# A change to a kernel

A Trainium2 kernel in raw Bass. Each change is traced through the code before it is run; then its result is given, and at the end why.

## The inputs

From the reference program:

~~~python
D_MODEL = 1024
BATCH = 1
SEQ = 256
DEPTH = 2
N_MIXERS = 2
N_REC_LAYERS = (DEPTH + 1) // 2
N_ATT_LAYERS = DEPTH // 2
EPS = 1e-6
D_RNN = D_MODEL
RG_BLOCKS = 4
RG_BW = D_RNN // RG_BLOCKS
CONV_W = 4
RG_C = 8.0
H_ATT = 16
D_QK = 64
D_V = 64
D_LAT = 128
H_IDX = 8
D_IDX = 64
TOPK_MAX = 256
Q_BLOCK = 128
ATT_SCALE = D_QK ** -0.5
IDX_W_SCALE = (H_IDX ** -0.5) * (D_IDX ** -0.5)
ATT_IN_SPLITS = [H_ATT * D_QK,
                 H_ATT * D_QK + D_LAT,
                 H_ATT * D_QK + D_LAT + H_IDX * D_IDX,
                 H_ATT * D_QK + D_LAT + H_IDX * D_IDX + D_IDX]
ATT_IN_DIM = ATT_IN_SPLITS[-1] + H_IDX
NUM_BUCKETS = 32
MAX_DISTANCE = 128
MAX_EXACT = NUM_BUCKETS // 2
D_FF = 4 * D_MODEL
DEPTH_2 = 1
GRID_W = 64
CTX_LEN = 256
D_BRANCH = D_MODEL // 2
NA_HEAD_DIM = 64
NA_HEADS = D_BRANCH // NA_HEAD_DIM
WIN_ROWS = 8
WIN_COLS = 16
Q_COLS = 16
BAND_COLS = min(Q_COLS + WIN_COLS, GRID_W)
SHORT_CONV_W = 3
CONF_CONV_W = 31
N_BRANCH = 3
NEG_INF = -1e30
def setup_inputs(seed=0):
    out = dict(first_inputs(seed))
    for name, value in second_inputs(seed + 1).items():
        if name != "x":
            out[name + "_2"] = value
    return out
def setup_inputs(seed=0):
    import zlib
    import numpy as np
    out = dict(_drawn_inputs(seed))
    spreads = {}
    factors = {'rec_b_a': 8.0,
     'rec_b_x': 8.0,
     'att_kv_norm_g': 7.488,
     'ctx_2': 2.742,
     'q_norm_g_2': 8.0,
     'k_norm_g_2': 8.0,
     'rpb_2': 52.912,
     'conv_conf_b_2': 8.0,
     'ln_conf_g_2': 5.851,
     'ln_conf_b_2': 25.811}
    for name, (base, spread) in spreads.items():
        noise = np.random.default_rng([zlib.crc32(name.encode()), seed]).standard_normal(out[name].shape)
        drawn = base * np.exp(spread * noise) if base else spread * noise
        out[name] = __import__('jax').numpy.asarray(drawn.astype(out[name].dtype))
    for name, factor in factors.items():
        out[name] = (out[name] * factor).astype(out[name].dtype)
    return out
~~~

## The kernel

This version passes the check below. Parts that the changes do not touch are left out, as marked.

~~~python
from contextlib import ExitStack
import numpy as np
import concourse.bass as bass
from concourse import mybir
F32 = mybir.dt.float32
F32R = mybir.dt.float32r
ACT = mybir.ActivationFunctionType
ALU = mybir.AluOpType
P = 128
S = 256
D = 1024
DT = D // P
FF = 4 * D
FT = FF // P
EPS = 1e-6
# ... lines 16 to 37 left out
STAGES = [("xr", 4), ("w_ax0", 1), ("gate0", 1), ("w_ax1", 1), ("gate1", 3), ("rec_out", 4), ("up0", 16), ("down0", 16),
# ... lines 39 to 42 left out
U0 = {}
_u = 0
for _n, _c in STAGES:
    U0[_n] = _u
# ... lines 47 to 58 left out
COLS = [("g_mix0", 8), ("g_mlp0", 8), ("g_mix1", 8), ("g_mlp1", 8), ("g_final", 8), ("conv_w", 32), ("conv_b", 8),
# ... lines 60 to 70 left out
class Chain:
    def __init__(self, eng, sem):
        self.eng, self.sem, self.n = eng, sem, 0
    def __call__(self, ins):
        ins.then_inc(self.sem, 1)
        self.n += 1
        return self.n
    def wait(self, n=None):
        self.eng.wait_ge(self.sem, self.n if n is None else n)
# ... lines 80 to 96 left out
def build(nc, w, ada_w, x_in, ctx_in, cond_in, cols_in, wi_in, relb_in, rpb_in, c_ident, c_caus, c_oh, c_grp, c_grpT, c_col,
          rel_scratch, out):
    with ExitStack() as ctx:
        def sb(name, shape, dt=F32, scope=ctx):
            return scope.enter_context(nc.sbuf_tensor(name, shape, dt))
        def sem(name):
            return ctx.enter_context(nc.semaphore(name))
# ... lines 104 to 110 left out
        ones = sb("ones", [P, P])
        ident = sb("ident", [P, P])
        eps = sb("eps", [P, 1])
# ... lines 114 to 123 left out
        eps2 = sb("eps2", [P, 1])
# ... lines 125 to 187 left out
            V = sb("V", [P, QB, D], F32, room)
            csq = sb("csq", [P, S], F32, room)
            crt = sb("crt", [P, S], F32, room)
            cri = sb("cri", [P, S], F32, room)
            cn = sb("cn", [P, S], F32, room)
            cnh = sb("cnh", [P, S], F32R, room)
            cnl = sb("cnl", [P, S], F32R, room)
            wiw = sb("wiw", [P, DT, H_IDX], F32, room)
            wih = sb("wih", [P, DT, H_IDX], F32R, room)
            wil = sb("wil", [P, DT, H_IDX], F32R, room)
            wi = sb("wi", [P, QB, H_IDX], F32, room)
            rtok = sb("rtok", [P, QB], F32, room)
            caus = sb("caus", [P, P + S], F32, room)
            amask = sb("amask", [P, P + S], F32, room)
            rl = sb("rl", [P, 2, 512], F32, room)
            score = sb("score", [P, P + S], F32, room)
            m8 = sb("m8", [P, 8], F32, room)
            relB = sb("relB", [P, H1, S], F32, room)
            bm = sb("bm", [P, 2, 512], F32, room)
            lt = sb("lt", [P, 2, 512], F32, room)
            pt = sb("pt", [P, 3, 512], F32, room)
            pT = sb("pT", [P, 2, 512], F32, room)
            nm = sb("nm", [P, 2, 4], F32, room)
            den = sb("den", [P, 2, 4], F32, room)
            rden = sb("rden", [P, 2, 4], F32, room)
        bank = [ctx.enter_context(nc.psum_tensor(f"bank{i}", [P, 512], F32)) for i in range(8)]
        LOGIT = (bank[4], bank[5])
        TURN = bank[6]
        OUTB = bank[7]
        names = """x_loaded cols_loaded consts_loaded rel_loaded w_hi_ready w_lo_ready chunk_used bank_emptied
            act_bank_emptied ada_used ada_summed cond_loaded cond_ready ones_ready x_hi_ready x_lo_ready
            squares_summed sum_in_psum root_ready rstd_ready dve_chain act_chain pool_chain rel_psum rel_table
            rel_stored rel_bias_loaded mask_ready bias_ready bias2_ready k_full v_full kv_emptied gate_ready conv_ready conv_hi conv_lo rg_bank_read lam_parts lam_ready
            decay_ready a2_ready ixc_ready one_minus_a2 rg_scale y_ready y_hi y_lo h_hi h_square h_lo wi_loaded wi_hi wi_lo
            wi_psum c_square c_sum c_root c_normed c_hi c_lo dots_full dots_relu dots_used logits_full logits_read
            exp_ready probs_ready probs_turned turned_copied outs_full outs_hi outs_lo ctx_loaded ctx_scaled
            ctx_modulated ctx_hi ctx_lo h5_squares h5_sum h5_root h5_ready h5_hi h5_lo consts5_loaded qk_squared qk_sums
            qk_root qk_rstd qk_spread qk_normed logits2_full logits2_read exp2_ready probs2_ready probs2_turned
            turned2_copied outs2_full outs2_copied conf_in conf_conv conf_sum conf_centred conf_squared conf_var
            conf_root conf_normed conf_act cv_ready short_conv yb_ready ya_ready yc_ready ys_hi ys_lo merged_ready
            merged_hi merged_lo out_ready out_stored borders_ready borders5_ready""".split()
        S_ = {n: sem(n) for n in names}
        s_raw = [sem(f"raw_loaded{i}") for i in range(4)]
        s_adaw = [sem(f"ada_loaded{i}") for i in range(2)]
        s_bl = [sem(f"bias_loaded{i}") for i in range(2)]
        def col(name, i=0, n=1):
            return cols[:, C0[name] + i:C0[name] + i + n]
        def wide(ap, n=2):
            return ap.unsqueeze(1).to_broadcast([P, n, S])
        def two(b):
            return b[:, :].rearrange("p (a n) -> p a n", a=2)
        def x5(t):
            return (bb if t < BT else bc)[:, t % BT]
        block = ctx.enter_context(nc.Block())
        GROUPS = [(0, 4 * i, 4, e, P) for i in range(2) for e in range(2)] + \
                 [(1, 2 * i, 2, e, S) for i in range(4) for e in range(2)]
        NG = len(GROUPS)
        NG2 = 2 * H2
        YS = (8, 0, 4)
# ... lines 247 to 254 stand in the diff
                        sp.wait_ge(S_["w_lo_ready"], q * 8 + 2 * r + c - 3)
                    sp.dma_start(raw[:, (2 * r + c) % 4], w[q * 8 + 2 * r + c]).then_inc(s_raw[(2 * r + c) % 4], 16)
            quads(sp, 0, UNITS, load)
            for j in range(4):
                sp.wait_ge(S_["out_ready"], 2 * j + 2)
                sp.dma_start(out[:, 2 * j:2 * j + 2], x[:, 2 * j:2 * j + 2]).then_inc(S_["out_stored"], 16)
            sp.wait_ge(S_["out_stored"], 64)
        @block.gpsimd
# ... lines 263 to 268 stand in the diff
            pool.dma_start(cond[:], bass.AP(tensor=cond_in.tensor, offset=0, ap=[[0, P], [1, 2 * D]]))\
                .then_inc(S_["cond_loaded"], 16)
            def load_ada(i):
                if i >= 2:
                    pool.wait_ge(S_["ada_used"], i - 1)
                pool.dma_start(ada_raw[:, i % 2], ada_w[i]).then_inc(s_adaw[i % 2], 16)
            def load_ada_beside(q, r, u0):
                if isinstance(q, int):
                    n = q * 4 + r - u0
                    load_ada({0: 6, 1: 7, 14: 14, 15: 15}[n])
                elif r % 2:
                    q0, a = u0 // 4 + 1, r // 2
                    pool.wait_ge(S_["ada_used"], q * 2 + (8 + a - 2 * q0 - 1))
# ... lines 282 to 290 stand in the diff
                    pool.wait_ge(S_["sum_in_psum"], k)
                ch.link(G.memset(acc[:], 0.0))
            def add_squares(src, t, dst, last):
                ch.link(G.tensor_tensor(t, src, src, ALU.mult))
                ins = G.tensor_tensor(dst, dst, t, ALU.add)
                if last:
                    ins.then_inc(S_["squares_summed"], 1)
                else:
                    ch.link(ins)
            def squares_by_pair(src, k, ready, after=None):
                zero_acc(k)
                for j in range(4):
                    ready(j)
                    add_squares(src[:, 2 * j:2 * j + 2], sqt[:], acc[:], j == 3)
                    if after:
                        after(j)
            def squares_by_tile(k, f0, before=None, after=None):
                zero_acc(k)
                for m in range(DT):
                    if before:
                        before(m)
                    pool.wait_ge(S_["bank_emptied"], f0 + m + 1)
# ... lines 313 to 319 stand in the diff
            for h in range(2):
                for n in (2 * h, 2 * h + 1):
                    t2 = slice(2 * n, 2 * n + 2)
                    pool.wait_ge(S_["rg_bank_read"], 8 * h + 4 + 2 * (n % 2) + 2)
                    G.tensor_tensor(iu[:, t2], iu[:, t2], xc[:, t2], ALU.mult).then_inc(S_["ixc_ready"], 1)
                for n in (2 * h, 2 * h + 1):
                    t2 = slice(2 * n, 2 * n + 2)
                    pool.wait_ge(S_["decay_ready"], 2 * n + 2)
                    G.tensor_tensor(a2[:, t2], ra[:, t2], ra[:, t2], ALU.mult).then_inc(S_["a2_ready"], 1)
            squares_by_pair(x, 1, lambda j: pool.wait_ge(S_["bank_emptied"], F0["rec_out"] + j + 1),
                            after=lambda j: load_ada(2 + j))
            def mlp_squares(name):
                u0, f0 = U0["up" + name], F0["up" + name]
                def square(q, r):
                    pool.wait_ge(S_["bank_emptied"], q * 4 + (r + 1 - u0 + f0))
                    G.tensor_tensor(sqb[:, r % 2], tq[:, r % 2], tq[:, r % 2], ALU.mult).then_inc(S_["h_square"], 1)
                    if name == "0":
                        load_ada_beside(q, r, u0)
                quads(pool, u0, u0 + NUNITS["up" + name], square)
            mlp_squares("0")
            pool.wait_ge(S_["chunk_used"], 2 * U0["up0"])
            pool.dma_start(cx[:], ctx_in).then_inc(S_["ctx_loaded"], 16)
            squares_by_tile(2, F0["down0"], after=lambda m: [load_ada(i + 2) for i in ADA_DOWN[m] if i + 2 < ADA_M])
            pool.wait_ge(S_["rel_stored"], 16)
            pool.dma_start(wiw[:], wi_in).then_inc(S_["wi_loaded"], 16)
            pool.dma_start(caus[:], c_caus).then_inc(S_["wi_loaded"], 16)
            pool.dma_start(relB[:], bass.AP(tensor=rel_scratch.tensor, offset=P - 1,
                                            ap=[[H1 * RLEN - 1, P], [RLEN, H1], [1, S]])).then_inc(S_["rel_bias_loaded"], 16)
            pool.wait_ge(S_["bank_emptied"], F0["lat"] + 1)
            G.tensor_tensor(csq[:], ci[:, 0], ci[:, 0], ALU.mult).then_inc(S_["c_square"], 1)
            squares_by_pair(cx, 3, lambda j: pool.wait_ge(S_["ctx_loaded"], 16))
            pool.wait_ge(S_["rel_bias_loaded"], 16)
            for g in range(NG):
# ... lines 353 to 357 left out
                G.tensor_tensor(bm[:, g % 2].rearrange("p (h k) -> p h k", h=nh), relB[:, 2 * t0 + e:2 * (t0 + nh):2, S - nk:S],
                                am.unsqueeze(1).to_broadcast([P, nh, nk]), ALU.add).then_inc(S_["bias_ready"], 1)
            squares_by_pair(x, 4, lambda j: pool.wait_ge(S_["bank_emptied"], F0["att_out"] + j + 1))
            mlp_squares("1")
            def scale_ctx(m):
                if m == 0:
                    pool.wait_ge(S_["rstd_ready"], 4)
                G.tensor_tensor(cx[:, m], cx[:, m], rctx[:], ALU.mult).then_inc(S_["ctx_scaled"], 1)
# ... lines 366 to 379 left out
            def mask_bias(h):
                pool.wait_ge(s_bl[h % 2], 64 * (h // 2 + 1))
                G.tensor_tensor(bl[:, h % 2, :, 0:S], bl[:, h % 2, :, 0:S], wide(colm[:]), ALU.add)\
                    .then_inc(S_["bias2_ready"], 1)
            G.memset(bl[:, :, :, S:2 * S], 0.0).then_inc(S_["borders5_ready"], 1)
            load_bias(0)
            load_bias(1)
            G.memset(cvp[:, :, 0:1], 0.0).then_inc(S_["borders5_ready"], 1)
            G.memset(cvp[:, :, S + 1:S + 2], 0.0).then_inc(S_["borders5_ready"], 1)
            G.memset(up[:, :, 0:CC_W // 2], 0.0).then_inc(S_["borders5_ready"], 1)
            G.memset(up[:, :, S + CC_W // 2:], 0.0).then_inc(S_["borders5_ready"], 1)
            for i, (src, name) in enumerate(((kk[:, :, S:2 * S], "ck"), (kk[:, :, 0:S], "k"), (q2[:], "q2"))):
                pool.wait_ge(S_["bank_emptied"], F0[name] + 2)
                G.tensor_tensor(qsq[i][:], src, src, ALU.mult).then_inc(S_["qk_squared"], 1)
# ... lines 394 to 400 left out
            ch.link(G.tensor_tensor(bb[:], bb[:], bz[:], ALU.mult))
            pool.wait_ge(S_["short_conv"], BT)
            G.tensor_tensor(bb[:], bb[:], bc[:], ALU.mult).then_inc(S_["yb_ready"], 1)
            pool.wait_ge(S_["outs2_copied"], NG2)
            G.tensor_tensor(oT[:], oT[:], za[:], ALU.mult).then_inc(S_["ya_ready"], 1)
            pool.wait_ge(S_["conf_centred"], 1)
            G.tensor_tensor(ca[:], cu[:], cu[:], ALU.mult).then_inc(S_["conf_squared"], 1)
        @block.tensor
        def _(pe):
# ... lines 410 to 415 left out
            def chunk_ready(q, r, c):
                pe.wait_ge(S_["w_lo_ready"], q * 8 + 2 * r + c + 1)
            def emptied(n, s="bank_emptied"):
                if not (isinstance(n, int) and n < 2):
                    pe.wait_ge(S_[s], n - 1)
            def gemm(u0, n, f0, rhs, parity=None, banks=(0, 1), s="bank_emptied", first_wait=None, free=None):
                def unit(q, r):
                    par = (r - u0 + f0) % 2
                    b = bank[banks[par]]
                    if free is not None:
                        free(q * 4 + r - u0)
                    else:
                        emptied(q * 4 + (r - u0 + f0), s)
                    for c in range(2):
                        chunk_ready(q, r, c)
                        for k in range(DT):
                            if first_wait is not None and c == 0 and isinstance(q, int) and q * 4 + r == u0:
                                first_wait(k)
                            mm = acc3(b[:, c * S:(c + 1) * S], (2 * r + c) % 4, k * P, *rhs(k), k == 0, k == DT - 1)
                        mm.then_inc(S_["chunk_used"], 1)
                quads(pe, u0, u0 + n, unit)
            def stage(name, rhs, skip=0, n=None, **kw):
                n = NUNITS[name] - skip if n is None else n
                gemm(U0[name] + skip, n, F0[name] + skip, rhs, **kw)
            def xs(k):
                return xh[:, k], xl[:, k]
            def hcs(k):
                return hch[:, k], hcl[:, k]
            def square_sum(k):
                pe.wait_ge(S_["squares_summed"], k + 1)
                if k:
                    pe.wait_ge(S_["root_ready"], k)
                mmul(TURN[:, 0:S], ones[:], acc[:, 0], start=True, stop=False)
                mmul(TURN[:, 0:S], ones[:], acc[:, 1], start=False, stop=True).then_inc(S_["sum_in_psum"], 1)
            pe.wait_ge(S_["ones_ready"], 2)
            pe.wait_ge(S_["rel_loaded"], 32)
            mmul(bank[4][0:H1, 0:RLEN], relb[:], reloh[:], start=True, stop=True).then_inc(S_["rel_psum"], 1)
            stage("xr", xs, n=1, first_wait=lambda k: pe.wait_ge(S_["x_lo_ready"], k + 1))
            square_sum(0)
            stage("xr", xs, skip=1)
            pe.wait_ge(S_["rel_table"], 1)
            def block_gates(h):
                u = U0[f"w_ax{h}"]
                for i in range(2):
                    chunk_ready(0, 0, 2 * u + i)
                    for e in range(2):
                        blk, b = 2 * h + e, 2 * i + e
                        if h:
                            pe.wait_ge(S_["rg_bank_read"], 2 * b + 2)
                        if i == 0:
                            pe.wait_ge(S_["conv_lo"], blk + 1)
                        for m in range(2):
                            for k in range(2):
                                mm = acc3(bank[2 + b][:, m * S:(m + 1) * S], (2 * u + i) % 4, (e * 4 + m * 2 + k) * P,
                                          xch[:, 2 * blk + k], xcl[:, 2 * blk + k], k == 0, k == 1)
                    mm.then_inc(S_["chunk_used"], 1)
            block_gates(0)
            gemm(U0["gate0"], 1, F0["gate"], xs)
            block_gates(1)
            gemm(U0["gate1"], 3, F0["gate"] + 1, xs)
            stage("rec_out", lambda k: (xch[:, k], xcl[:, k]), first_wait=lambda k: pe.wait_ge(S_["y_lo"], k // 2 + 1))
            def mlp(name, i, ks):
                base = (8, 24)[i]
                stage("up" + name, xs, n=1, first_wait=lambda k: pe.wait_ge(S_["x_lo_ready"], base + k + 1))
                square_sum(ks)
                stage("up" + name, xs, skip=1)
                u0, f0 = U0["down" + name], F0["down" + name]
                def unit(q, r):
# ... lines 484 to 486 left out
                    if half == 0:
                        pe.wait_ge(S_["bank_emptied"], q * 2 + ((r - u0) // 2 + f0 - 1))
                    for c in range(2):
# ... lines 490 to 495 left out
                        mm.then_inc(S_["chunk_used"], 1)
# ... lines 497 to 510 left out
            for b in range(QB):
                mm = mmul(OUTB[:, 16 + b:17 + b], R[0:1, 0, b * P:(b + 1) * P], ones[0:1, 0:1], start=True, stop=True)
# ... lines 513 to 515 left out
            mmul(TURN[:, 0:S], ones[:], csq[:], start=True, stop=True).then_inc(S_["c_sum"], 1)
# ... lines 517 to 525 left out
            pe.wait_ge(S_["bank_emptied"], F0["lat"] + 3)
# ... lines 527 to 534 left out
            pe.wait_ge(S_["bank_emptied"], F0["q"] + 4)
# ... lines 536 to 540 left out
            mm.then_inc(S_["chunk_used"], 1)
# ... lines 542 to 554 left out
            mm.then_inc(S_["chunk_used"], 1)
# ... lines 556 to 583 left out
            pe.wait_ge(S_["consts_loaded"], 16)
# ... lines 585 to 600 left out
            mmul(OUTB[:, 0:S], ones[:], h5_acc, start=True, stop=True).then_inc(S_["h5_sum"], 1)
            square_sum(5)
            stage("ck", hcs, skip=1)
            def values(name, rh, rlo, unit):
                u, f0 = U0[name] + unit, F0[name]
                if unit == 0:
                    pe.wait_ge(S_["bank_emptied"], f0)
                for c in range(2):
# ... lines 609 to 619 left out
                    mm.then_inc(S_["chunk_used"], 1)
# ... lines 621 to 650 left out
            def outs2(g):
                h = g // 2
                pe.wait_ge(S_["turned2_copied"], g + 1)
                if g:
                    pe.wait_ge(S_["outs2_copied"], g)
# ... lines 656 to 658 left out
                mm.then_inc(S_["outs2_full"], 1)
            def attend(u):
# ... lines 661 to 663 left out
                if 3 <= g < NG2 + 3:
                    turn(pt2, 3, "probs2_ready", "turned2_copied", "probs2_turned", g - 3)
# ... lines 666 to 680 left out
            pe.wait_ge(S_["conf_conv"], 1)
            for t in range(BT):
                mm = mmul(TURN[:, 0:S], ones[:], cu[:, t], start=t == 0, stop=t == BT - 1)
            mm.then_inc(S_["conf_sum"], 1)
            for i in range(5, 7):
                gemm(U0["gates"] + i, 1, G0["gates"] + i, xs, banks=(2, 3), s="act_bank_emptied")
            pe.wait_ge(S_["conf_squared"], 1)
            for t in range(BT):
                mm = mmul(OUTB[:, 0:S], ones[:], ca[:, t], start=t == 0, stop=t == BT - 1)
            mm.then_inc(S_["conf_var"], 1)
            gemm(U0["gates"] + 7, 5, G0["gates"] + 7, xs, banks=(2, 3), s="act_bank_emptied")
            for i, name in enumerate(("out_a", "out_b", "out_c")):
                pe.wait_ge(S_["ys_lo"], i + 1)
                for j in range(4):
# ... lines 695 to 701 left out
                    mm.then_inc(S_["chunk_used"], 1)
            def free_out(j):
                if j < 2:
                    pe.wait_ge(S_["bank_emptied"], F0["w_o2"] + j - 1)
                else:
                    pe.wait_ge(S_["out_ready"], 2 * (j - 1))
            for j in range(4):
                gemm(U0["w_o2"] + j, 1, F0["w_o2"] + j, hcs, free=lambda _, j=j: free_out(j),
                     first_wait=(lambda k: pe.wait_ge(S_["merged_lo"], k // 2 + 1)) if j == 0 else None)
        @block.scalar
        def _(act):
            A = nc.scalar.activation
            ch = Chain(act, S_["act_chain"])
            def split(q, r):
                for c in range(2):
                    sl = (2 * r + c) % 4
                    if not (isinstance(q, int) and 8 * q + 2 * r + c < 4):
                        act.wait_ge(S_["chunk_used"], q * 8 + (2 * r + c - 3))
                    act.wait_ge(s_raw[sl], q * 32 + 16 * ((2 * r + c) // 4 + 1))
                    A(whi[:, sl], raw[:, sl], ACT.Copy).then_inc(S_["w_hi_ready"], 1)
            def next_split(q, r):
                if r == 3:
                    split(q + 1, 0)
                elif not (isinstance(q, int) and q * 4 + r == UNITS - 1):
                    split(q, r + 1)
            def ahead(u):
                next_split(u // 4, u % 4)
            def x_hi(t, g):
                A(xh[:, t], x[:, t], ACT.Copy, scale=col(g, t)).then_inc(S_["x_hi_ready"], 1)
            def root(k):
                act.wait_ge(S_["sum_in_psum"], k + 1)
                if k:
# ... lines 734 to 744 stand in the diff
            A(lamt[:, 3], col("lam", 0, 8), ACT.Relu, scale=-1.0).then_inc(S_["lam_parts"], 1)
            ahead(0)
            root(0)
            def conv_hi(j):
                act.wait_ge(S_["conv_ready"], 2 * j + 2)
                A(xch[:, 2 * j:2 * j + 2], xc[:, 2 * j:2 * j + 2], ACT.Copy).then_inc(S_["conv_hi"], 1)
            def gelu(j):
                act.wait_ge(S_["bank_emptied"], F0["gate"] + j + 1)
                A(gate[:, 2 * j:2 * j + 2], gate[:, 2 * j:2 * j + 2], ACT.Gelu_apprx_tanh).then_inc(S_["gate_ready"], 1)
            def sigmoids(h):
                for i, (dst, b) in enumerate(((ra, "b_a"), (iu, "b_x"))):
                    act.wait_ge(S_["chunk_used"], 2 * U0[f"w_ax{h}"] + i + 1)
                    for e in range(4):
                        t = 4 * h + e
                        A(dst[:, t], bank[2 + 2 * i + e // 2][:, (e % 2) * S:(e % 2 + 1) * S], ACT.Sigmoid,
                          bias=col(b, t)).then_inc(S_["rg_bank_read"], 1)
            def tanhs(h):
                act.wait_ge(S_["rg_bank_read"], 8 * h + 4)
                for t in range(4 * h, 4 * h + 4):
                    ins = A(tv[:, t], ra[:, t], ACT.Tanh, scale=lamt[:, 4, t:t + 1])
                ch(ins)
            def decays(h):
                ch.wait()
                for t in range(4 * h, 4 * h + 4):
                    A(ra[:, t], ra[:, t], ACT.Exp, scale=lamt[:, 5, t:t + 1]).then_inc(S_["decay_ready"], 1)
            def rg_root(n):
                act.wait_ge(S_["one_minus_a2"], n + 1)
                A(a2[:, 2 * n:2 * n + 2], tv[:, 2 * n:2 * n + 2], ACT.Sqrt).then_inc(S_["rg_scale"], 1)
            def y_hi(n):
                act.wait_ge(S_["y_ready"], n + 1)
                A(xch[:, 2 * n:2 * n + 2], iu[:, 2 * n:2 * n + 2], ACT.Copy).then_inc(S_["y_hi"], 1)
            ahead(1)
            act.wait_ge(S_["cond_loaded"], 16)
            A(cond[:], cond[:], ACT.Silu).then_inc(S_["cond_ready"], 1)
            ahead(2)
            conv_hi(0)
            ahead(3)
            conv_hi(1)
            ahead(4)
            conv_hi(2)
            sigmoids(0)
            act.wait_ge(S_["lam_ready"], 2)
            tanhs(0)
            ahead(5)
            conv_hi(3)
            decays(0)
            ahead(6)
            sigmoids(1)
            tanhs(1)
            ahead(7)
            decays(1)
            for n in range(4):
                rg_root(n)
            ahead(8)
            gelu(0)
# ... lines 800 to 807 stand in the diff
            for j in range(4):
                ahead(U0["rec_out"] + j)
                act.wait_ge(S_["bank_emptied"], F0["rec_out"] + j + 1)
                x_hi(2 * j, "g_mlp0")
                x_hi(2 * j + 1, "g_mlp0")
            def mlp(name, k, g_next, base):
                u0, f0 = U0["up" + name], F0["up" + name]
                def unit(q, r):
                    next_split(q, r)
                    if isinstance(q, int) and q * 4 + r == u0:
                        root(k)
                    act.wait_ge(S_["bank_emptied"], q * 4 + (r + 1 - u0 + f0))
                    act.wait_ge(S_["ones_ready"], 3)
                    A(hhi[:, bass.ds(q * 8 + 2 * (r - u0), 2)], tq[:, r % 2], ACT.Square).then_inc(S_["h_hi"], 1)
                quads(act, u0, u0 + NUNITS["up" + name], unit)
                for m in range(DT):
                    u = U0["down" + name] + 2 * m
                    ahead(u)
                    ahead(u + 1)
                    act.wait_ge(S_["bank_emptied"], F0["down" + name] + m + 1)
                    if g_next:
                        x_hi(m, g_next)
                    if name == "1":
                        act.wait_ge(S_["ctx_modulated"], m + 1)
                        A(hch[:, m], cx[:, m], ACT.Copy).then_inc(S_["ctx_hi"], 1)
            mlp("0", 1, "g_mix1", 0)
            act.wait_ge(S_["wi_loaded"], 32)
# ... lines 835 to 840 left out
            A(crt[:], TURN[:, 0:S], ACT.Sqrt, bias=eps[:], scale=1.0 / LAT).then_inc(S_["c_root"], 1)
# ... lines 842 to 854 left out
            for j in range(4):
                if j < 3:
                    act.wait_ge(S_["k_full"], j + 1)
                else:
                    act.wait_ge(S_["chunk_used"], 2 * U0["ukuv"] + 1)
                A(kT[:, 2 * j:2 * j + 2], two(bank[j]), ACT.Copy).then_inc(S_["kv_emptied"], 1)
            for j in range(4):
                if j < 3:
                    act.wait_ge(S_["v_full"], j + 1)
                else:
                    act.wait_ge(S_["chunk_used"], 2 * U0["ukuv"] + 2)
# ... lines 866 to 894 left out
            for j in range(4):
                ahead(U0["att_out"] + j)
                act.wait_ge(S_["bank_emptied"], F0["att_out"] + j + 1)
                x_hi(2 * j, "g_mlp1")
                x_hi(2 * j + 1, "g_mlp1")
# ... lines 900 to 902 left out
            A(h5_rt, OUTB[:, 0:S], ACT.Sqrt, bias=eps2[:], scale=1.0 / D).then_inc(S_["h5_root"], 1)
# ... lines 904 to 920 left out
            A(rq, OUTB[0:24, 0:S], ACT.Sqrt, bias=eps[0:24], scale=1.0 / 64).then_inc(S_["qk_root"], 1)
# ... lines 922 to 930 left out
            def copy_turned2(g):
                act.wait_ge(S_["probs2_turned"], g + 1)
                if g >= 2:
                    act.wait_ge(S_["outs2_full"], g - 1)
                A(pT2[:, g % 2], TURN[:, :], ACT.Copy).then_inc(S_["turned2_copied"], 1)
            def copy_out2(g):
                h, b = g // 2, g % 2
                lo = 64 * (h % 2)
                act.wait_ge(S_["outs2_full"], g + 1)
                A(oT[lo:lo + 64, h // 2, b * P:(b + 1) * P], OUTB[lo:lo + 64, 0:P], ACT.Copy)\
                    .then_inc(S_["outs2_copied"], 1)
# ... lines 942 to 949 left out
            def empty(name, i, dst, fn):
                act.wait_ge(S_["chunk_used"], 2 * (U0[name] + i) + 2)
# ... lines 952 to 969 left out
            def ys_hi(i):
                act.wait_ge(S_[("ya_ready", "yb_ready", "yc_ready")[i]], 1)
                A(xh[:, YS[i]:YS[i] + 4], (oT, bb, cu)[i][:], ACT.Copy).then_inc(S_["ys_hi"], 1)
            for i in range(5, 12):
# ... lines 974 to 977 left out
                if i == 7:
                    act.wait_ge(S_["conf_var"], 1)
                    act.wait_ge(S_["rstd_ready"], 6)
                    A(rt[:], OUTB[:, 0:S], ACT.Sqrt, bias=eps[:], scale=1.0 / DB).then_inc(S_["conf_root"], 1)
                if i == 8:
                    ys_hi(0)
                if i == 9:
                    act.wait_ge(S_["conf_normed"], 1)
                    for t in range(BT):
                        A(cu[:, t], cu[:, t], ACT.Silu, scale=col("ln_g", t), bias=col("ln_b", t))\
                            .then_inc(S_["conf_act"], 1)
            act.wait_ge(S_["chunk_used"], 2 * U0["out_a"])
            ys_hi(1)
            ys_hi(2)
# ... lines 992 to 994 left out
            for j in range(4):
                act.wait_ge(S_["merged_ready"], j + 1)
# ... lines 997 to 1000 left out
        def _(dve):
            V_ = nc.vector
            ch = Chain(dve, S_["dve_chain"])
            def split(q, r):
                for c in range(2):
                    sl = (2 * r + c) % 4
                    dve.wait_ge(S_["w_hi_ready"], q * 8 + (2 * r + c + 1))
                    V_.tensor_tensor(wlo[:, sl], raw[:, sl], whi[:, sl].bitcast(F32), ALU.subtract)\
                        .then_inc(S_["w_lo_ready"], 1)
            def next_split(q, r):
                if r == 3:
                    split(q + 1, 0)
                elif not (isinstance(q, int) and q * 4 + r == UNITS - 1):
                    split(q, r + 1)
            def ahead(u):
                next_split(u // 4, u % 4)
            def x_lo(t, g, n):
                dve.wait_ge(S_["x_hi_ready"], n)
                V_.scalar_tensor_tensor(xl[:, t], x[:, t], col(g, t), xh[:, t].bitcast(F32), ALU.mult, ALU.subtract)\
                    .then_inc(S_["x_lo_ready"], 1)
            def rstd(k, dst):
                dve.wait_ge(S_["root_ready"], k + 1)
                V_.reciprocal(dst, rt[:]).then_inc(S_["rstd_ready"], 1)
                dve.wait_ge(S_["rstd_ready"], k + 1)
            def full(u, c=1):
                dve.wait_ge(S_["chunk_used"], 2 * u + c + 1)
            def emptied(ins):
                ins.then_inc(S_["bank_emptied"], 1)
            def add_to_x(name, j, x2):
                full(U0[name] + j)
                b = bank[(F0[name] + j) % 2]
# ... lines 1032 to 1037 stand in the diff
            V_.tensor_copy(relt[:], bank[4][0:H1, 0:RLEN]).then_inc(S_["rel_table"], 1)
            V_.tensor_scalar(qg8[:], col("q_g"), 64.0 ** -0.5, None, ALU.mult)
            dve.wait_ge(S_["lam_parts"], 2)
            ch.link(V_.tensor_tensor(lamt[:, 1], lamt[:, 2], lamt[:, 3], ALU.add))
            V_.tensor_scalar(lamt[:, 4], lamt[:, 1], RG_C, None, ALU.mult).then_inc(S_["lam_ready"], 1)
            V_.tensor_scalar(lamt[:, 5], lamt[:, 1], -RG_C, None, ALU.mult).then_inc(S_["lam_ready"], 1)
            def conv(j):
                for k in range(CONV_W):
                    for t in (2 * j, 2 * j + 1):
                        wk = col("conv_w", k * DT + t)
                        if k == 0:
                            ins = V_.tensor_scalar(xc[:, t], xr[:, t, 0:S], wk, col("conv_b", t), ALU.mult, ALU.add)
                        else:
                            ins = V_.scalar_tensor_tensor(xc[:, t], xr[:, t, k:k + S], wk, xc[:, t], ALU.mult, ALU.add)
                        if k == CONV_W - 1:
                            ins.then_inc(S_["conv_ready"], 1)
                        else:
                            ch(ins)
                            if t % 2:
                                ch.wait()
            def y_lo(n):
                dve.wait_ge(S_["y_hi"], n + 1)
                V_.tensor_tensor(xcl[:, 2 * n:2 * n + 2], iu[:, 2 * n:2 * n + 2],
                                 xch[:, 2 * n:2 * n + 2].bitcast(F32), ALU.subtract).then_inc(S_["y_lo"], 1)
            def h5_lo(t):
                dve.wait_ge(S_["h5_hi"], t + 1)
                V_.tensor_tensor(xl[:, t], x5(t), xh[:, t].bitcast(F32), ALU.subtract).then_inc(S_["h5_lo"], 1)
# ... lines 1065 to 1068 left out
            def empty_gate(j, u):
                full(u)
                emptied(V_.tensor_tensor(gate[:, 2 * j:2 * j + 2], two(bank[j % 2]), wide(R[:, 0]), ALU.mult))
# ... lines 1072 to 1082 left out
                    ch(V_.tensor_tensor_scan(tv[:, t], ra[:, t], iu[:, t], 0.0, ALU.mult, ALU.add))
                ch.wait()
            def y(n):
                t2 = slice(2 * n, 2 * n + 2)
                dve.wait_ge(S_["gate_ready"], n + 1)
                V_.tensor_tensor(iu[:, t2], tv[:, t2], gate[:, t2], ALU.mult).then_inc(S_["y_ready"], 1)
            for u in range(4):
                ahead(u)
                if u == 0:
                    rstd(0, R[:, 0])
                if u >= 2:
                    conv_lo(u - 2)
                full(u)
                emptied(V_.tensor_tensor(xr[:, 2 * u:2 * u + 2, CONV_W - 1:], two(bank[u % 2]), wide(R[:, 0]), ALU.mult))
                if u:
                    if u == 1:
                        dve.wait_ge(S_["borders_ready"], 1)
                    dve.wait_ge(S_["bank_emptied"], u)
                    conv(u - 1)
            ahead(4)
            conv_lo(2)
            dve.wait_ge(S_["bank_emptied"], 4)
            conv(3)
            ahead(5)
            conv_lo(3)
            empty_gate(0, U0["gate0"])
            ahead(6)
# ... lines 1110 to 1129 stand in the diff
            y(3)
            y_lo(3)
            def ada_sums(slot, used, dst, conds):
                for c in range(conds):
                    if c:
                        ch.wait()
                    elif used is not None:
                        dve.wait_ge(S_["ada_used"], used)
                    ins = V_.tensor_tensor_reduce(ada_prod[:], ada_raw[:, slot], cond[:, c], 1.0, 0.0, ALU.mult,
                                                  ALU.add, dst(c))
                    if c < conds - 1:
                        ch(ins)
                ins.then_inc(S_["ada_used"], 1)
            def ada_tile(i):
                t = ADA_ORDER[i]
                if i == 0:
                    dve.wait_ge(S_["cond_ready"], 1)
                dve.wait_ge(s_adaw[i % 2], 16 * (i // 2 + 1))
                ada_sums(i % 2, i if i else None, lambda c: ada[:, t, c:c + 1], 1 if t >= 2 * DT else 2)
            def ada_beside(q, r, u0):
                if isinstance(q, int):
                    ada_tile({0: 4, 1: 5, 14: 12, 15: 13}[q * 4 + r - u0])
                elif r % 2:
                    q0, a = u0 // 4 + 1, r // 2
                    dve.wait_ge(s_adaw[a], q * 16 + 16 * (4 - q0))
                    dve.wait_ge(S_["ada_used"], q * 2 + (6 + a - 2 * q0))
                    for c in range(2):
# ... lines 1157 to 1167 left out
            def mlp(name, i, k, g_next, base):
# ... lines 1169 to 1175 left out
                def unit(q, r):
# ... lines 1177 to 1180 left out
                    dve.wait_ge(S_["chunk_used"], q * 8 + (2 * r + 2))
# ... lines 1182 to 1189 left out
                for m in range(DT):
# ... lines 1191 to 1207 left out
                    if name == "1":
                        dve.wait_ge(S_["bank_emptied"], F0["down1"] + m + 1)
# ... lines 1210 to 1331 left out
            ch.link(V_.tensor_scalar(gf2[:], gf2[:], EPS, None, ALU.add))
# ... lines 1333 to 1416 left out
            for name in ("cg", "za", "cz", "bb", "bc", "bv", "bz"):
                for i in range(2):
# ... lines 1419 to 1425 left out
                    if name == "bv":
                        full(u)
                        if i == 0:
                            dve.wait_ge(S_["borders5_ready"], 5)
                            dve.wait_ge(S_["bank_emptied"], F0["bc"] + 2)
                        emptied(V_.tensor_tensor(cvp[:, t2, 1:S + 1], bc[:, t2], two(bank[(F0[name] + i) % 2]), ALU.mult))
                    attend(u)
                    if name == "za" and i == 0:
                        dve.wait_ge(S_["act_bank_emptied"], G0["cg"] + 2)
                        dve.wait_ge(S_["bank_emptied"], F0["ca"] + 2)
# ... lines 1436 to 1440 left out
            dve.wait_ge(S_["bank_emptied"], F0["bv"] + 2)
            for k in range(SC_W):
                for t in range(BT):
# ... lines 1444 to 1448 left out
                    if k == SC_W - 1:
                        ins.then_inc(S_["short_conv"], 1)
# ... lines 1451 to 1454 left out
            def ys_lo(i):
                dve.wait_ge(S_[("ya_ready", "yb_ready", "yc_ready")[i]], 1)
                dve.wait_ge(S_["ys_hi"], i + 1)
                t = slice(YS[i], YS[i] + 4)
                V_.tensor_tensor(xl[:, t], (oT, bb, cu)[i][:], xh[:, t].bitcast(F32), ALU.subtract).then_inc(S_["ys_lo"], 1)
            for i in range(12):
# ... lines 1461 to 1465 left out
                if i == 3:
# ... lines 1467 to 1472 left out
                    ins.then_inc(S_["conf_conv"], 1)
                if i == 5:
                    dve.wait_ge(S_["conf_sum"], 1)
                    dve.wait_ge(S_["conf_conv"], 1)
                    V_.scalar_tensor_tensor(cu[:], wide(TURN[:, 0:S], BT), -1.0 / DB, cu[:], ALU.mult, ALU.add)\
                        .then_inc(S_["conf_centred"], 1)
# ... lines 1479 to 1483 left out
                if i == 8:
                    ch.wait()
                    dve.wait_ge(S_["conf_root"], 1)
                    ch.link(V_.reciprocal(R[:, 0], rt[:]))
                    V_.tensor_tensor(cu[:], cu[:], wide(R[:, 0], BT), ALU.mult).then_inc(S_["conf_normed"], 1)
                if i == 9:
                    ys_lo(0)
                if i == 10:
                    dve.wait_ge(S_["conf_act"], BT)
                    V_.tensor_tensor(cu[:], cu[:], cz[:], ALU.mult).then_inc(S_["yc_ready"], 1)
            ys_lo(1)
            ys_lo(2)
# ... lines 1496 to 1500 left out
            for i, name in enumerate(("out_a", "out_b", "out_c")):
                for j in range(4):
                    if j % 2 == 0:
                        ahead(U0[name] + j // 2)
                    dve.wait_ge(S_["chunk_used"], 2 * U0[name] + j + 1)
# ... lines 1506 to 1512 left out
                    dve.wait_ge(S_["bank_emptied"], F0[name] + j + 1)
                    ins = V_.tensor_tensor(dst, dst, g, ALU.add)
                    if i == 2:
                        ins.then_inc(S_["merged_ready"], 1)
# ... lines 1517 to 1554 left out
def lay_weights(i):
# ... lines 1556 to 1558 left out
    g["gate0"], g["gate1"] = gate[:1], gate[1:]
# ... lines 1560 to 1588 left out
def lay_cols(i):
# ... lines 1590 to 1592 left out
    parts = {"g_mix0": i["norm_mix_g"][0], "g_mlp0": i["norm_mlp_g"][0], "g_mix1": i["norm_mix_g"][1],
# ... lines 1594 to 1602 left out
def kernel(**inputs):
# ... lines 1604 to 1609 left out
    arrays = {
        "weights": lay_weights(i), "ada_w": np.ascontiguousarray(ada), "x_in": by_feature(i["x"][0]),
# ... lines 1612 to 1624 left out
~~~

## The check

Each version is built for the chip and then run in the instruction-level simulator with its race detector on. The run must end, and the outputs must be finite and agree with the reference within bounds. A version can fail by a data race, a semaphore race, a deadlock, NaN or inf, wrong values, a read of memory that it has not written, or a refusal by the build. The simulator fills memory that was never written with NaN and refuses most reads of bytes that still belong to an earlier tile.

## Change 1, to the kernel above

~~~diff
--- before.py
+++ after.py
@@ -247,8 +247,9 @@
         L2_UNIT = U0["cg"] - 1
         @block.sync
         def _(sp):
-            sp.dma_start(x[:], x_in).then_inc(S_["x_loaded"], 16)
             sp.dma_start(cols[:], cols_in).then_inc(S_["cols_loaded"], 16)
+            for h in range(2):
+                sp.dma_start(x[:, 4 * h:4 * h + 4], x_in[:, 4 * h:4 * h + 4]).then_inc(S_["x_loaded"], 16)
             def load(q, r):
                 for c in range(2):
                     if not (isinstance(q, int) and q == 0 and r < 2):
@@ -263,6 +264,9 @@
         def _(pool):
             ch = Chain(pool, S_["pool_chain"])
             G = nc.gpsimd
+            G.memset(ones[:], 1.0).then_inc(S_["ones_ready"], 1)
+            G.memset(eps[:], EPS).then_inc(S_["ones_ready"], 1)
+            G.memset(eps2[:], EPS * EPS).then_inc(S_["ones_ready"], 1)
             pool.dma_start(reloh[:], c_oh).then_inc(S_["rel_loaded"], 16)
             pool.dma_start(relb[:], relb_in).then_inc(S_["rel_loaded"], 16)
             pool.dma_start(ident[:], c_ident).then_inc(S_["consts_loaded"], 16)
@@ -282,9 +286,6 @@
                     pool.dma_start(ada_raw[:, a], ada_w[q * 2 + (8 + a - 2 * q0)]).then_inc(s_adaw[a], 16)
             load_ada(0)
             load_ada(1)
-            G.memset(ones[:], 1.0).then_inc(S_["ones_ready"], 1)
-            G.memset(eps[:], EPS).then_inc(S_["ones_ready"], 1)
-            G.memset(eps2[:], EPS * EPS).then_inc(S_["ones_ready"], 1)
             G.memset(xr[:, :, 0:CONV_W - 1], 0.0).then_inc(S_["borders_ready"], 1)
             def zero_acc(k):
                 if k:
@@ -313,7 +314,7 @@
                     add_squares(x[:, m], sqt[:, 0], acc[:, m % 2], m == DT - 1)
                     if after:
                         after(m)
-            squares_by_pair(x, 0, lambda j: pool.wait_ge(S_["x_loaded"], 16))
+            squares_by_pair(x, 0, lambda j: pool.wait_ge(S_["x_loaded"], 16 * (j // 2 + 1)))
             pool.wait_ge(S_["rel_table"], 1)
             pool.dma_start(rel_scratch.rearrange("p h j -> h p j"), relt[:].unsqueeze(1).to_broadcast([H1, P, RLEN]))\
                 .then_inc(S_["rel_stored"], 16)
@@ -734,11 +735,12 @@
                     act.wait_ge(S_["rstd_ready"], k)
                 A(rt[:], TURN[:, 0:S], ACT.Sqrt, bias=eps[:], scale=1.0 / D).then_inc(S_["root_ready"], 1)
             act.wait_ge(S_["cols_loaded"], 16)
-            act.wait_ge(S_["x_loaded"], 16)
+            for h in range(2):
+                act.wait_ge(S_["x_loaded"], 16 * (h + 1))
+                for t in range(4 * h, 4 * h + 4):
+                    x_hi(t, "g_mix0")
+            split(0, 0)
             act.wait_ge(S_["ones_ready"], 3)
-            for t in range(DT):
-                x_hi(t, "g_mix0")
-            split(0, 0)
             ch.link(A(lamt[:, 0], col("lam", 0, 8), ACT.Abs))
             ch.link(A(lamt[:, 1], lamt[:, 0], ACT.Exp, scale=-1.0))
             A(lamt[:, 2], lamt[:, 1], ACT.Ln, bias=ones[:, 0:1]).then_inc(S_["lam_parts"], 1)
@@ -800,8 +802,8 @@
             gelu(1)
             y_hi(0)
             gelu(2)
+            ahead(9)
             y_hi(1)
-            ahead(9)
             y_hi(2)
             gelu(3)
             y_hi(3)
@@ -1032,6 +1034,8 @@
                 emptied(V_.tensor_tensor(x2, two(b), x2, ALU.add))
             dve.wait_ge(S_["cols_loaded"], 16)
             for t in range(DT):
+                if t % 4 == 0:
+                    dve.wait_ge(S_["x_loaded"], 16 * (t // 4 + 1))
                 x_lo(t, "g_mix0", t + 1)
             split(0, 0)
             dve.wait_ge(S_["rel_psum"], 1)
@@ -1110,20 +1114,20 @@
             one_minus_a2(0)
             one_minus_a2(1)
             ahead(7)
+            empty_gate(1, U0["gate1"])
             one_minus_a2(2)
             one_minus_a2(3)
-            empty_gate(1, U0["gate1"])
             scan(0)
             ahead(8)
             y(0)
+            empty_gate(2, U0["gate1"] + 1)
             scan(1)
             y(1)
             y_lo(0)
-            empty_gate(2, U0["gate1"] + 1)
+            ahead(9)
             scan(2)
+            y(2)
             y_lo(1)
-            ahead(9)
-            y(2)
             scan(3)
             empty_gate(3, U0["gate1"] + 2)
             y_lo(2)
~~~

### Trace

1. The diff, hunk by hunk.
 - Sync: the one `x` load becomes two, tiles 0-3 and 4-7, each adding 16 to `x_loaded`. The `cols` load moves first.
 - Pool: the memsets of `ones`, `eps`, `eps2` move ahead of the loads. `ones_ready` still reaches 3.
 - Pool: `squares_by_pair(x, 0, ...)` waits `x_loaded` at `16 * (j // 2 + 1)`.
 - Scalar: `x_hi` runs in two halves behind waits of 16 and 32. `split(0, 0)` precedes the `ones_ready` wait.
 - Scalar: `ahead(9)` moves before `y_hi(1)`.
 - Vector: `x_lo` gains waits of 16 and 32 on `x_loaded`.
 - Vector: `empty_gate(1)`, `empty_gate(2)`, `ahead(9)`, `y(2)` and `y_lo(1)` change places. These touch `gate`, banks 0/1, `wlo`, `tv`, `iu`, `xcl`.

2. Sync loads. The lines are `for h in range(2):` and `sp.dma_start(x[:, 4 * h:4 * h + 4], x_in[:, 4 * h:4 * h + 4]).then_inc(S_["x_loaded"], 16)`. For h=0 the destination is tiles 0-3 and for h=1 tiles 4-7, each tile 256 fp32. Shapes match, and the two destinations are disjoint. No `sp.wait_ge` stands between the two issues, so both are in flight together. `x_loaded` goes from 0 to 32 in total.

3. Can `x_loaded` >= 16 be reached without the first half having landed? The Trainium skill, under "Why a DMA increments its semaphore by 16 and not by 1", states that each participating engine posts its own +1 and that, when two DMAs in flight share a semaphore, early completions of the later one can fill the count of the earlier. With 128 partitions outermost, each half uses 16 engines. Suppose engines 0-11 have finished both halves (24 increments) and engines 12-15 neither. The value is then at least 16 while the partitions served by engines 12-15 still lack tiles 0-3.

4. Does the issue order on one queue close this? "Two DMAs through the same engine are not ordered", and the 16 engines are independent. A strongly ordered increment orders only one engine's own writes. Nothing makes the first 16 increments belong to h=0. The waits at 16 are therefore met by a mixture of increments from two DMAs.

5. Which instructions trust the value 16?
 - Scalar: `act.wait_ge(S_["x_loaded"], 16 * (h + 1))` with h=0, followed by `x_hi` on t=0..3, reading `x[:, 0..3]`.
 - Pool: j=0 and j=1 wait 16, then read `x[:, 0:4]`; j=2 and j=3 wait 32.
 - Vector: t=0 waits 16, t=4 waits 32.
 The waits at 32 are sound, being the full total. The vector wait at 16 is followed by `x_hi_ready`, which rests on the scalar wait at 16, so no independent proof arrives. The earlier `cols_loaded` wait concerns a different semaphore and a different DMA. No line closes the wait at 16.

6. How do other shared load semaphores in the file behave? `rel_loaded` gets two DMAs and is waited for at 32. `wi_loaded` gets two and is waited for at 32. `out_stored` gets four and is waited for at 64. Weight chunks use one `s_raw` per slot, and a slot's reload follows `w_lo_ready`. `ada_raw` uses one `s_adaw` per slot. A partial total over two unordered in-flight DMAs is new with this change.

7. Pool memsets. `ones`, `eps` and `eps2` are written before any wait, giving `ones_ready` 1, 2, 3. PE waits 2 before reading `ones`. Scalar waits 3 before the Ln with `bias=ones[:, 0:1]` and before `root(0)` with `bias=eps[:]`. The scalar work ahead of that wait, `x_hi` and `split(0, 0)`, is Copy activations reading `x`, a column scale and `raw`. `cols_loaded` 16 still stands before them. Nothing reads the constants early.

8. Can moving scalar `ahead(9)` deadlock? Units are xr 0-3, w_ax0 4, gate0 5, w_ax1 6, gate1 7-9, rec_out 10-13. `ahead(9)` is `next_split(2, 1)`, so `split(2, 2)`, unit 10, chunks 20 and 21. It waits `chunk_used` at 16+4-3 = 17, then 18, which is unit 8. PE unit 8 has gate index 2, `emptied(6)`, so it needs `bank_emptied` 5, given by `empty_gate(0)`. Its `w_lo_ready` 17 and 18 come from vector `ahead(7)`. Scalar `gelu(2)`, just before, needs `bank_emptied` 7, from `empty_gate(2)`. `y_hi(0)` needs `y_ready` 1, from `y(0)`. All of these stand before vector `ahead(9)`.

9. The vector order is `ahead(7)`, `empty_gate(1)`, `one_minus_a2(2)`, `(3)`, `scan(0)`, `ahead(8)`, `y(0)`, `empty_gate(2)`, `scan(1)`, `y(1)`, `y_lo(0)`, `ahead(9)`, `scan(2)`, `y(2)`, `y_lo(1)`, `scan(3)`.
 - `empty_gate(1)`: `full(7)` needs `chunk_used` 16. PE unit 7 needs `bank_emptied` 4 and `w_lo_ready` 16, from `ahead(6)`. PE must first pass `block_gates(1)`, which needs `rg_bank_read` up to 8, from `sigmoids(0)`, and `conv_lo` 4, both issued earlier.
 - `empty_gate(2)`: `full(8)` needs 18, satisfied as in step 8.
 - `y(0)` needs `gate_ready` 1: scalar `gelu(0)` follows `ahead(8)`, which needs `chunk_used` 16 only.
 - `ahead(9)` on vector needs `w_hi_ready` 22. Scalar reaches it after `gelu(2)` and `y_hi(0)`, both satisfied.
 - `y(2)` needs `gate_ready` 3, from `gelu(2)`.
 - `y_lo(1)` needs `y_hi` 2, after scalar `ahead(9)`; `y(1)` precedes it.
 No cycle appears. The increments of `bank_emptied` keep the order gate 0, 1, 2, 3, so parity and counts hold.

10. Same-engine data across the moved vector lines: each scan is followed by `ch.wait()` before its `y`, and the moved `empty_gate` calls write `gate[:, 2:4]` and `gate[:, 4:6]`, which scans and `one_minus_a2` do not use as far as printed. Part of the scan and `one_minus_a2` bodies is left out, and the verdict does not rest on them.

11. Weighing. The reordering of gates, scans and weight splits keeps its producers in place. The fault is the partial wait on `x_loaded`: value 16 can be reached by increments of either half, at the load of `x`, on scalar, pool and vector alike. The unordered increments exist on every schedule. An actual read of unlanded `x` is its possible consequence, a data race or a NaN, and ranks below. The forecast is that the race detector will reject the wait at 16 as a semaphore race.

Verdict before the run: it fails with a semaphore race (chance of passing: 9 in 100).

### Result

The version failed with a semaphore race.

~~~text
SemaphoreRace: Activation (I-6737) waits for semaphore $100 x_loaded >= 16, which can be met by SP (I-53) (incremented it to 16) and also by SP (I-54) (incremented it to 32): on hardware the wait may pass after either.
~~~

## Trying a fix

Steps 3 to 5 found it: Activation I-6737 is the scalar wait with h=0, `x_loaded` >= 16, and SP I-53 and I-54 are the two half loads raising it to 16 and 32. Each half needs its own count, for scalar, pool and vector alike.

~~~diff
--- before.py
+++ after.py
@@ -231,4 +231,5 @@
         s_adaw = [sem(f"ada_loaded{i}") for i in range(2)]
         s_bl = [sem(f"bias_loaded{i}") for i in range(2)]
+        s_x = [S_["x_loaded"], sem("x_half_loaded")]
         def col(name, i=0, n=1):
             return cols[:, C0[name] + i:C0[name] + i + n]
@@ -250,5 +251,5 @@
             sp.dma_start(cols[:], cols_in).then_inc(S_["cols_loaded"], 16)
             for h in range(2):
-                sp.dma_start(x[:, 4 * h:4 * h + 4], x_in[:, 4 * h:4 * h + 4]).then_inc(S_["x_loaded"], 16)
+                sp.dma_start(x[:, 4 * h:4 * h + 4], x_in[:, 4 * h:4 * h + 4]).then_inc(s_x[h], 16)
             def load(q, r):
                 for c in range(2):
@@ -315,5 +316,5 @@
                     if after:
                         after(m)
-            squares_by_pair(x, 0, lambda j: pool.wait_ge(S_["x_loaded"], 16 * (j // 2 + 1)))
+            squares_by_pair(x, 0, lambda j: pool.wait_ge(s_x[j // 2], 16))
             pool.wait_ge(S_["rel_table"], 1)
             pool.dma_start(rel_scratch.rearrange("p h j -> h p j"), relt[:].unsqueeze(1).to_broadcast([H1, P, RLEN]))\
@@ -737,5 +738,5 @@
             act.wait_ge(S_["cols_loaded"], 16)
             for h in range(2):
-                act.wait_ge(S_["x_loaded"], 16 * (h + 1))
+                act.wait_ge(s_x[h], 16)
                 for t in range(4 * h, 4 * h + 4):
                     x_hi(t, "g_mix0")
@@ -1036,5 +1037,5 @@
             for t in range(DT):
                 if t % 4 == 0:
-                    dve.wait_ge(S_["x_loaded"], 16 * (t // 4 + 1))
+                    dve.wait_ge(s_x[t // 4], 16)
                 x_lo(t, "g_mix0", t + 1)
             split(0, 0)
~~~

Each half now has one DMA and one semaphore, so 16 is its full count and every reader waits for the half it reads. The printed names and lists give 130 semaphores before the patch and 131 after, within the 256 on the core, of which some are reserved, unless left-out lines create many. The first fault may have hidden one in the moved gate, scan or split lines; steps 8 to 10 found no cycle, though some bodies are left out. Passing is likely. Chance of passing: 88 in 100.

The patched version passed the check.

The run confirms that the whole patched version passes, though it was not run on a chip. The patch cures the fault: `s_x[h]` counts one DMA, and 16 is its full total. Both loads stay in flight together, so nothing of the change is given up. The reordered gates, scans and `ahead(9)` passed along with it but were not tested alone. No other printed place needs mending.

## Why change 1 failed

What decides is the rule that, for loads in flight on one semaphore, a wait below the full total is sound only where each increment it does not count is ordered after the wait, or after the increments that it counts. The second half load is ordered after neither. The Trainium skill's DMA page gives the ground: the engines that share a transfer finish independently. Before the change one DMA fed `x_loaded`, so 16 was its full total. By the skill page a chip could read partitions of `x` that have not landed, so it would be harmed too (not run).

The trace in hindsight. The forecast was right. Steps 2 to 5 decided it: two loads in flight on one semaphore, with waits for half the total. Recounting gives the same values in steps 8 and 9: `chunk_used` 17 and 18, `bank_emptied` 5 and 7, `w_hi_ready` 22. One remark in step 9 is too narrow: scalar `ahead(8)` does not need `chunk_used` 16 only, since `split` also waits on `s_raw` for raw chunks 18 and 19. The loads of those chunks wait for `w_lo_ready` up to 16, which vector `ahead(6)` gives earlier, so the finding stands. Step 10 rested partly on left-out scan bodies and said so. The patched version keeps the reordered gates, scans and `ahead(9)`, and it passes, which bears out the finding of no deadlock in steps 8 and 9.

To carry over. When one load is split into several DMAs in flight on the same semaphore, check every wait for less than the full total. Issuing all pieces from one queue does not order their increments. A piece that is waited for alone needs its own semaphore, or the later pieces must be issued only once their issuer is ordered after that wait, or after the increments that it counts.
